# A change to a kernel

A Trainium2 kernel in raw Bass. Each change is traced through the code before it is run; then its result is given, and at the end why.

## The inputs

From the reference program:

~~~python
D_MODEL = 1024
BATCH = 1
SEQ = 512
DEPTH = 2
GRID_W = 64
Q_BLOCK = 128
HEAD_DIM = 64
EPS = 1e-6
A_HEADS = 8
A_KV_HEADS = 2
A_GROUP = A_HEADS // A_KV_HEADS
A_WIDTH = A_HEADS * HEAD_DIM
A_KV_WIDTH = A_KV_HEADS * HEAD_DIM
ROPE_THETA = 10000.0
B_WIDTH = D_MODEL // 2
B_GROUPS = 8
CONV_WIDTH = 31
EVEN_IN = A_WIDTH + 2 * A_KV_WIDTH + 2 * B_WIDTH
EVEN_MIX = A_WIDTH + B_WIDTH
C_HEADS = 8
C_HEAD_DIM = D_MODEL // (2 * C_HEADS)
C_WIDTH = 2 * C_HEADS * C_HEAD_DIM
ODD_IN = 3 * C_WIDTH
REL_BUCKETS = 32
REL_MAX_DIST = 128
MOE_GROUPS = 4
MOE_PER_GROUP = 8
MOE_EXPERTS = MOE_GROUPS * MOE_PER_GROUP
MOE_TOPK = 2
MOE_HIDDEN = 512
MOE_BLOCK = 128
N_EVEN = (DEPTH + 1) // 2
N_ODD = DEPTH // 2
kernel_name = 'hybrid_gqa_conformer_diffattn_hmoe_encoder'
_drawn_inputs = setup_inputs
def setup_inputs(seed: int = 0) -> dict:
    key = jax.random.key(seed)
    ks = jax.random.split(key, 32)
    f32 = jnp.float32
    def nrm(k, shape, scale):
        return jax.random.normal(k, shape, f32) * scale
    def gain(k, shape):
        return 1.0 + 0.02 * jax.random.normal(k, shape, f32)
    D = D_MODEL
    return {
        'x': jax.random.normal(ks[0], (BATCH, SEQ, D), f32),
        'norm_mix': gain(ks[1], (DEPTH, D)),
        'norm_ffn': gain(ks[2], (DEPTH, D)),
        'norm_final': gain(ks[3], (D,)),
        'ev_w_in': nrm(ks[4], (N_EVEN, D, EVEN_IN), D ** -0.5),
        'ev_q_norm': gain(ks[5], (N_EVEN, HEAD_DIM)),
        'ev_k_norm': gain(ks[6], (N_EVEN, HEAD_DIM)),
        'ev_conv_w': nrm(ks[7], (N_EVEN, CONV_WIDTH, B_WIDTH), CONV_WIDTH ** -0.5),
        'ev_conv_b': nrm(ks[8], (N_EVEN, B_WIDTH), 0.02),
        'ev_gn_g': gain(ks[9], (N_EVEN, B_WIDTH)),
        'ev_gn_b': nrm(ks[10], (N_EVEN, B_WIDTH), 0.02),
        'ev_w_out': nrm(ks[11], (N_EVEN, EVEN_MIX, D), EVEN_MIX ** -0.5),
        'od_w_in': nrm(ks[12], (N_ODD, D, ODD_IN), D ** -0.5),
        'od_lam_q1': nrm(ks[13], (N_ODD, C_HEAD_DIM), 0.1),
        'od_lam_k1': nrm(ks[14], (N_ODD, C_HEAD_DIM), 0.1),
        'od_lam_q2': nrm(ks[15], (N_ODD, C_HEAD_DIM), 0.1),
        'od_lam_k2': nrm(ks[16], (N_ODD, C_HEAD_DIM), 0.1),
        'od_subln': gain(ks[17], (N_ODD, 2 * C_HEAD_DIM)),
        'od_w_out': nrm(ks[18], (N_ODD, C_WIDTH, D), C_WIDTH ** -0.5),
        'rel_bias': nrm(ks[19], (REL_BUCKETS, C_HEADS), 0.5),
        'moe_w_group': nrm(ks[20], (DEPTH, D, MOE_GROUPS), D ** -0.5),
        'moe_b_group': nrm(ks[21], (DEPTH, MOE_GROUPS), 0.01),
        'moe_w_expert': nrm(ks[22], (DEPTH, D, MOE_EXPERTS), D ** -0.5),
        'moe_b_expert': nrm(ks[23], (DEPTH, MOE_EXPERTS), 0.01),
        'moe_w1': nrm(ks[24], (DEPTH, MOE_EXPERTS, D, MOE_HIDDEN), D ** -0.5),
        'moe_w3': nrm(ks[25], (DEPTH, MOE_EXPERTS, D, MOE_HIDDEN), D ** -0.5),
        'moe_w2': nrm(ks[26], (DEPTH, MOE_EXPERTS, MOE_HIDDEN, D), MOE_HIDDEN ** -0.5),
    }
def setup_inputs(seed=0):
    import zlib
    import numpy as np
    out = dict(_drawn_inputs(seed))
    spreads = {}
    factors = {'norm_final': 9.07,
     'ev_q_norm': 5.047,
     'ev_k_norm': 4.614,
     'moe_b_group': 15.189,
     'od_subln': 3.725,
     'moe_b_expert': 2.721}
    for name, (base, spread) in spreads.items():
        noise = np.random.default_rng([zlib.crc32(name.encode()), seed]).standard_normal(out[name].shape)
        drawn = base * np.exp(spread * noise) if base else spread * noise
        out[name] = __import__('jax').numpy.asarray(drawn.astype(out[name].dtype))
    for name, factor in factors.items():
        out[name] = (out[name] * factor).astype(out[name].dtype)
    return out
~~~

## The kernel

This version passes the check below. Parts that the changes do not touch are left out, as marked.

~~~python
import math
P = 128
T, D = 512, 1024
TT, KD = T // P, D // P
DEPTH = 2
HD = 64
A_HEADS, A_KV = 8, 2
A_HEADS_PER_KV = A_HEADS // A_KV
CONV_W = 31
CONV_PE = 25
C_HEADS = 8
NG, NPG, NE = 4, 8, 32
# ... lines 13 to 17 left out
SLOT = 32
NQ = P // SLOT
DQ = D // NQ
NBLK = NE + 2 * T // SLOT
NTHR = T // SLOT - 1
PIECES = 10
# ... lines 24 to 28 left out
C_COLS = {}
# ... lines 30 to 44 left out
def build(nc, x, consts, params, bucket, norm_final, ev_w_in, ev_w_out, od_w_in, od_w_out, w1, w3, w2, out):
# ... lines 46 to 52 left out
    with ctx:
        base = (nc.sbuf_base + 127) // 128 * 128
        size_of = {F32: 4, F32R: 4, BF16: 2, I32: 4, U32: 4}
        class Region:
            def __init__(self, at, size):
                self.at, self.end = at, at + size
            def take(self, name, shape, dt=F32):
                n = size_of[dt]
                for s in shape[1:]:
                    n *= s
                n = (n + 31) // 32 * 32
                t = nc.alloc_sbuf_tensor_at(name, shape, dt, offset=self.at)
                self.at += n
                assert self.at <= self.end, name
                return t
        KB = 1024
        ctx.enter_context(nc.sbuf_tensor("arena", [P, (nc.sbuf_usable_end - base) // 4 - 64], F32))
# ... lines 70 to 74 left out
        tail_at = ring_at + 144 * KB
        tail_size = nc.sbuf_usable_end - tail_at
        X = keep.take("X", [P, TT, D])
        CT = keep.take("CT", [P, C_W])
# ... lines 79 to 82 left out
        negone = keep.take("negone", [P, 1])
        iotaT = CT[:, C_COLS["ropec"][0]:C_COLS["ropec"][0] + T]
# ... lines 85 to 90 left out
        rows = Region(rows_at, 16 * KB)
        HN = rows.take("HN", [P, TT, D])
        PT = Region(rows_at, 16 * KB).take("PT", [P, 2, TT, T])
        PT0 = Region(rows_at, 16 * KB).take("PT0", [P, 2, 2, TT, P])
        ropetmp = Region(rows_at, 16 * KB).take("ropetmp", [P, TT, 640])
        mw = Region(rows_at + 8 * KB, 8 * KB)
        xg = mw.take("xg", [P, 2, DQ])
        xs = mw.take("xs", [P, DQ])
        xT = mw.take("xT", [P, KD, SLOT])
        hh = mw.take("hh", [2 * SLOT, HH])
        sgate = mw.take("sgate", [P, HH])
        yhi, ylo = mw.take("yhi", [P, DQ], F32R), mw.take("ylo", [P, DQ], F32R)
# ... lines 103 to 108 stand in the diff
            at = ring_at + 16 * KB * k if k < PIECES - 1 else small_at
            WU.append(Region(at, 16 * KB).take(f"wu_{k}", [P, KD, FH]))
            WD.append(Region(at, 16 * KB).take(f"wd_{k}", [P, FK, D]))
        hTf = Region(rows_at, 16 * KB).take("hTf", [P, KD, T])
        gfin = Region(ring_at, 4 * KB).take("gfin", [P, D])
        m0 = Region(ring_at + 32 * KB, 112 * KB)
# ... lines 115 to 136 left out
        tl = Region(tail_at, tail_size)
        bkt = tl.take("bkt", [32, REL])
        line = tl.take("line", [8, REL])
        tl = Region(tail_at, tail_size)
        P0 = tl.take("P0", [P, 2, 2, T])
        taps = Region(tail_at, tail_size).take("taps", [P, 4, T])
        tl = Region(tail_at, tail_size)
# ... lines 144 to 146 left out
        tl = Region(tail_at, tail_size)
        junk = tl.take("junk", [P, 512])
        tl = Region(tail_at, tail_size)
        HNA = tl.take("HNA", [P, 2, D])
        tl = Region(rows_at, 8 * KB)
# ... lines 152 to 191 left out
        tg = keep2.take("tg", [P, NBLK + 4, 2])
        tgc = keep2.take("tgc", [P, 2])
        blkI = keep2.take("blkI", [1, NE + 1], I32)
        nbk = keep2.take("nbk", [NE, NTHR + 3])
        nbb = keep2.take("nbb", [NE, P], BF16)
        BB = ctx.enter_context(nc.psum_tensor("bank", [P, 8, 512], F32))
        B = [BB[:, i, :] for i in range(8)]
        hh_t = B[2][:, 0:2 * SLOT], B[1][:, HH:HH + 2 * SLOT]
        hn_dram = [nc.dram_tensor(f"hn_dram{l}", (T, D), F32, kind="Internal").ap() for l in range(DEPTH)]
        line_dram = nc.dram_tensor("line_dram", (8, REL), F32, kind="Internal").ap()
        def sem(name):
            return ctx.enter_context(nc.semaphore(name))
# ... lines 204 to 210 stand in the diff
        s_gdone = sem("s_gdone")
        s_gfree = [sem("s_gfree0"), sem("s_gfree1")]
        s_last = [sem("s_last0"), sem("s_last1")]
        s_tab, s_wd, s_convd = sem("s_tab"), sem("s_wd"), sem("s_convd")
        s_cev = sem("s_cev")
        s_zsq, s_zss, s_zrs, s_zn, s_r2, s_rope = (sem(n) for n in ("s_zsq", "s_zss", "s_zrs", "s_zn", "s_r2", "s_rope"))
        s_qktr, s_qT, s_kT = sem("s_qktr"), sem("s_qT"), sem("s_kT")
        s_gmom, s_gcen, s_gsq, s_grs, s_gnr, s_gy = (sem(n) for n in ("s_gmom", "s_gcen", "s_gsq", "s_grs", "s_gnr", "s_gy"))
        s_s = [sem("s_s0"), sem("s_s1")]
        s_mx = [None, sem("s_mx1")]
        s_nmx = [sem("s_nmx0")]
        s_exp = [sem("s_exp0"), sem("s_exp1")]
        s_rs = [sem("s_rs0"), sem("s_rs1")]
        s_pn = [sem("s_pn0"), sem("s_pn1")]
        s_tr = [sem("s_tr0"), sem("s_tr1")]
        s_pt = [sem("s_pt0"), sem("s_pt1")]
        s_o = [sem("s_o0"), sem("s_o1")]
        s_cathi = [sem("s_cathi0"), sem("s_cathi1")]
        s_cat = [sem("s_cat0"), sem("s_cat1")]
        s_ps2, s_s2, s_wb = sem("s_ps2"), sem("s_s2"), [sem("s_wb0"), sem("s_wb1")]
        s_osb, s_osq, s_ms, s_on = (sem(n) for n in ("s_osb", "s_osq", "s_ms", "s_on"))
        s_hfd, s_hfps = sem("s_hfd"), sem("s_hfps")
        s_rsq, s_rln = sem("s_rsq"), sem("s_rln")
        s_var, s_pw, s_bc = (sem(n) for n in ("s_var", "s_pw", "s_bc"))
        s_ct, s_par, s_var2, s_row1 = sem("s_ct"), sem("s_par"), sem("s_var2"), sem("s_row1")
        s_mix = [sem("s_mix0"), sem("s_mix1")]
        def sems2(name):
            return [sem(f"{name}_{l}") for l in range(DEPTH)]
        s_hnst, s_lgps, s_rt, s_gexp, s_cnt, s_nb, s_bst, s_sel, s_idx, s_tabs = (
            sem(n) for n in ("s_hnst", "s_lgps", "s_rt", "s_gexp", "s_cnt", "s_nb", "s_bst",
                             "s_sel", "s_idx", "s_tabs"))
        s_piece = [sem(f"s_piece_{k}") for k in range(PIECES)]
        def slot_of(e, j):
            return (3 * e + j) % PIECES
        def expert_at(place):
            return place % NG * NPG + place // NG
# ... lines 247 to 250 left out
        s_icol, s_xtr, s_xT, s_g1, s_sg, s_h, s_htr, s_hT, s_g2, s_yev, s_sel1 = (
            sems2(n) for n in ("s_icol", "s_xtr", "s_xT", "s_g1", "s_sg", "s_h", "s_htr", "s_hT", "s_g2", "s_yev", "s_sel1"))
        s_mv = sems2("s_mv")
        s_h2, s_hT2 = sems2("s_h2"), sems2("s_hT2")
        s_tgc, s_gate = sems2("s_tgc"), sem("s_gate")
        s_sum, s_sumd, s_add, s_ylo, s_xcp = sems2("s_sum"), sems2("s_sumd"), sems2("s_add"), sems2("s_ylo"), sems2("s_xcp")
        s_mo = sems2("s_mo")
        s_xg = [sems2("s_xg_even"), sems2("s_xg_odd")]
        s_out, s_cbf = sem("s_out"), sem("s_cbf")
# ... lines 260 to 269 left out
        def load_group(sp, G, halves=range(2)):
# ... lines 271 to 306 left out
        def dense(pe, G, hi, lo, after=None, chunk=None, first=0, base=0):
# ... lines 308 to 312 left out
            for k in range(KD):
                u = 8 * G + k
                pe.wait_ge(s_ulo, u + 1)
                if chunk and (k or not first):
                    pe.wait_ge(chunk, base + max(k + 1, first))
# ... lines 318 to 344 left out
        def _(sp):
            sp.dma_start(CT[:, 0:P], consts[:, 0:P]).then_inc(s_ct, 16)
            for t in range(TT):
                sp.dma_start(X[:, t, :], x[0, t * P:t * P + P, :]).then_inc(s_x[t], 16)
# ... lines 349 to 353 left out
            def load_piece(l, e, j):
                k = slot_of(e, j)
                src = slice(expert_at(e), expert_at(e) + 1)
                if j < 2:
                    sp.dma_start(WU[k][:, :, :], (w1, w3)[j][l, src].rearrange("e (p k) f -> p (e k) f", p=P)).then_inc(s_piece[k], 16)
                else:
                    sp.dma_start(WD[k][:, :, :].rearrange("p (c a) d -> p c (a d)", c=2),
                                 w2[l, src].rearrange("e (c p a) d -> p (e c) (a d)", c=2, a=2)).then_inc(s_piece[k], 16)
            def load_last_up(l):
                for half in range(2):
                    ks = slice(half * KD // 2, (half + 1) * KD // 2)
# ... lines 365 to 370 stand in the diff
            def load_w2(l, e):
                load_piece(l, e, 2)
            for l in range(DEPTH):
                if l == 0:
# ... lines 375 to 383 left out
                    sp.dma_start(iotaT, consts[:, C_W:C_W + T]).then_inc(s_bktfin, 16)
# ... lines 385 to 392 left out
                else:
                    tot = sp.snap(sp.value_load(blkI[0:1, NE:NE + 1], min_val=NE, max_val=NBLK))
                    sp.wait_ge(s_g2[0], tot)
# ... lines 396 to 427 left out
                load_piece(l, 3, 0)
                def blocks_through(e):
                    return sp.snap(sp.value_load(blkI[0:1, e + 1:e + 2], min_val=1, max_val=NBLK))
                def refill(e):
                    down = blocks_through(e - 4) if e > 3 else None
                    up = blocks_through(e - 3)
                    if e > 3:
                        sp.wait_ge(s_g2[l], down)
                        if e < NE - 1:
                            load_piece(l, e, 0)
# ... lines 438 to 446 stand in the diff
            sp.wait_ge(s_g2[1], tot)
            sp.dma_start(gfin[:, :], norm_final.rearrange("(a d) -> a d", a=1).broadcast_to([P, D])).then_inc(s_bktfin, 16)
            sp.wait_ge(s_out, 16 * TT)
        @block.tensor
        def _(pe):
            ident = cst("ident")
            pe.wait_ge(s_ct, 16)
            def rows_to_features(l, half, t):
                pe.wait_ge(s_mix[l], TT * half + t + 1)
                bank = norm_bank(l, half, t)
                for k in range(4):
                    last = pe.transpose(bank[:, k * P:k * P + P], X[:, t, (4 * half + k) * P:(4 * half + k + 1) * P], ident)
# ... lines 459 to 466 left out
            def early_logits(l):
# ... lines 468 to 470 left out
                for t in range(TT):
                    first = hooks.get(t + 4)
# ... lines 473 to 485 left out
            def mixer0():
# ... lines 487 to 577 left out
            def mixer1():
# ... lines 579 to 641 left out
            def router(l):
                for t in range(TT):
                    rows_to_features(l, 1, t)
                for t in range(TT):
                    last = logits(l, 1, t)
                last.then_inc(s_lgps, 1)
                pe.wait_ge(s_rt, 3 * l + 3)
                pe.wait_ge(s_cbf, 3)
                for t in range(TT):
                    for u in range(t + 1):
                        last = pe.matmul(B[2][:, t * NE:t * NE + NE], cbf[:, 0 if u == t else 1, :], Mb[:, u, :],
                                         start=u == 0, stop=u == t)
                last.then_inc(s_cnt, 1)
                for t in range(TT):
                    last = pe.matmul(B[3][0:NE, 0:1], Mb[:, t, :], cbf[:, 1, 0:1], start=t == 0, stop=t == TT - 1)
                last.then_inc(s_cnt, 1)
                pe.wait_ge(s_nb, l + 1)
                pe.matmul(B[4][:, 0:NE + 1], nbb[:, :], cbf[0:NE, 2, 0:NE + 1], start=True, stop=True).then_inc(s_cnt, 1)
                pe.wait_ge(s_sel, 3 * l + 1)
                for t in range(TT):
                    row = X[:, t, :].rearrange("t (p k) -> t k p", k=KD)
                    for q in range(NQ):
                        last = pe.matmul(B[7][q * SLOT:q * SLOT + SLOT, 0:DQ].rearrange("s (a p) -> s a p", a=2), sel0[:, t, :], row[:, 2 * q:2 * q + 2, :],
                                         start=t == 0, stop=t == TT - 1)
                last.then_inc(s_idx, 1)
                pe.wait_ge(s_sel, 3 * l + 2)
                for j in range(8):
                    for q in range(NQ):
                        last = pe.matmul(B[5][q * SLOT:q * SLOT + SLOT, 0:NBLK + 4], slott[:, j, :], blksel[:, j, :], start=j == 0, stop=j == 7)
                last.then_inc(s_idx, 1)
                pe.wait_ge(s_xcp[l], 3)
                for a in range(2):
                    last = pe.transpose(B[0][:, a * P:a * P + P], xs[:, a * P:a * P + P], ident)
                last.then_inc(s_xtr[l], 1)
                pe.wait_ge(s_sel, 3 * l + 3)
                for j in range(8):
                    for q in range(NQ):
                        last = pe.matmul(B[6][q * SLOT:q * SLOT + SLOT, 0:NBLK + 4], slotv[:, j, :], blksel[:, j, :], start=j == 0, stop=j == 7)
                last.then_inc(s_idx, 1)
            def experts(l):
                pe.wait_ge(s_tabs, l + 1)
                def row_transposes(parts):
# ... lines 684 to 696 stand in the diff
                    at = slice(e, e + 1) if isinstance(i, int) else bass.ds(pe.snap(UNROLL * i + e), 1)
                    return pe.snap(pe.value_load(blkI[0:1, at], min_val=0, max_val=NBLK))
                def expert(e, b0, b1, i=0, ahead=True):
                    static = isinstance(i, int)
                    b2 = None
                    def wait_piece(j):
                        piece, count = landed(l, e, j)
                        pe.wait_ge(piece, count if static else 16 * 3 * UNROLL // PIECES * i + count)
                    with pe.Fori(b0, b1) as b:
                        final = e == NE - 1
                        if not final:
# ... lines 708 to 721 left out
                        pe.wait_ge(s_sel1[l], b + 1)
                        token_sums(0, {0: (s_add[l], 8 * b + 1)})
                        token_sums(1)
                        for a in range(2):
                            pe.wait_ge(*((s_tabs, l + 1), (s_ct, 16))[a])
                            pe.wait_ge((s_h, s_h2)[a][l], b + 1)
                            pe.transpose(hh_t[a], hh[:, a * P:a * P + P], ident[0:2 * SLOT, 0:2 * SLOT]
                                         ).then_inc(s_htr[l], 1)
                            if a == 0:
# ... lines 731 to 738 stand in the diff
                                for q in range(NQ):
# ... lines 740 to 747 stand in the diff
                    for e in range(UNROLL):
                        bounds = expert(e, *bounds, i, e < UNROLL - 1)
                rest = NE // UNROLL * UNROLL
                bounds = block_start(rest), block_start(rest + 1)
                for e in range(rest, NE):
# ... lines 753 to 776 stand in the diff
            def mixer_input(i, l, hi, ks=range(KD)):
                for k in ks:
# ... lines 779 to 805 left out
            def mixer0():
# ... lines 807 to 818 left out
                act.wait_ge(s_lam, 2)
                act.activation(lamt[:, 2:4], lamt[:, 0:2], ACT.Exp).then_inc(s_lam, 1)
# ... lines 821 to 839 left out
                def queries(j, bank):
                    act.wait_ge(s_qktr, j + 2)
                    act.activation(qT0[:, j, :], bank[:, :], ACT.Copy, scale=-HD ** -0.5).then_inc(s_qT, 1)
# ... lines 843 to 880 left out
                for c in range(4):
                    act.wait_ge(s_gy, c + 1)
# ... lines 883 to 890 stand in the diff
                for G in range(7, 12):
                    if G == 7:
# ... lines 893 to 940 left out
            def router(l):
                for t in range(TT):
                    squares(l, 1, t)
                def norm_rows(t):
                    return HNA[:, t, :] if t < 2 else HN[:, t, :]
                def store_rows(t):
                    act.wait_ge(s_hn, HN_BASE[2 * l + 1] + t + 1)
                    act.dma_start(hn_dram[l][t * P:t * P + P, :], norm_rows(t)).then_inc(s_hnst, 16)
                act.wait_ge(s_rsq, 2 * TT * (l + 1))
                act.wait_ge(s_rstd, l + 1)
                for t in range(TT):
                    if t == 2:
                        act.wait_ge(s_lgps, l + 1)
                    act.activation(norm_rows(t).rearrange("q (k p) -> q k p", k=KD), X[:, t, :].rearrange("q (p k) -> q k p", k=KD),
                                   ACT.Copy, scale=stats[:, 8 + t:9 + t]).then_inc(s_hn, 1)
                    if t >= 1:
                        store_rows(t - 1)
                store_rows(TT - 1)
                act.wait_ge(s_rt, 3 * l + 1)
                act.activation(r4[:, 8:12, :].rearrange("p a b -> p (a b)"), gd[:, :, :].rearrange("p t g -> p (t g)"), ACT.Exp).then_inc(s_gexp, 1)
                act.wait_ge(s_rt, 3 * l + 2)
                act.activation(r4[:, 5, :], r4[:, 4, :], ACT.Exp).then_inc(s_gexp, 1)
                act.wait_ge(s_hnst, 16 * TT * (l + 1))
                act.wait_ge(s_idx, 3 * l + 1)
                act.activation(xs[:, :], B[7][:, 0:DQ], ACT.Copy).then_inc(s_xcp[l], 1)
                act.activation(yhi[:, :], CT[:, 0:DQ], ACT.Copy, scale=0.0).then_inc(s_yev[l], 1)
                act.activation(ylo[:, :], CT[:, 0:DQ], ACT.Copy, scale=0.0).then_inc(s_ylo[l], 1)
            def experts(l):
                act.wait_ge(s_bst, l + 1)
                tot = act.snap(act.value_load(blkI[0:1, NE:NE + 1], min_val=NE, max_val=NBLK))
                act.wait_ge(s_xg[1][l], 16)
                act.wait_ge(s_xtr[l], 1)
                act.activation(xs[:, :], xg[:, 1, :], ACT.Copy).then_inc(s_xcp[l], 1)
                with act.Fori(0, tot) as b:
                    act.wait_ge(s_g1[l], b + 1)
                    for a in range(2):
                        act.activation(sgate[2 * SLOT:P, a * P:a * P + P], B[1][0:2 * SLOT, 0:HH].rearrange("q (p a) -> q a p", a=2)[:, a, :], ACT.Silu
                                       ).then_inc(s_sg[l], 1)
                    for a in range(2):
                        act.wait_ge(s_htr[l], 2 * b + a + 1)
                        act.activation(hT[:, :, :].rearrange("p (c a) s -> p a c s", c=2)[:, a, :, :],
                                       hh_t[a].rearrange("p (c s) -> p c s", c=2), ACT.Copy).then_inc((s_hT, s_hT2)[a][l], 1)
                    act.wait_ge(s_g2[l], b + 1)
                    act.wait_ge(s_sumd[l], b + 1)
                    act.wait_ge(s_tgc[l], b + 1)
                    act.activation(yhi[:, :], B[3][:, 0:DQ], ACT.Copy, scale=tgc[:, 1:2]).then_inc(s_yev[l], 1)
                    act.wait_ge(s_xg[0][l], 16 * ((b + 2) >> 1))
# ... lines 988 to 998 stand in the diff
        @block.vector
        def _(dve):
            def add_epsilon(i, t):
                dve.wait_ge(s_sq, TT * i + t + 1)
                dve.tensor_scalar(stats[:, 4 + t:5 + t], stats[:, t:t + 1], 1e-6, None, ALU.add).then_inc(s_var2, 1)
            def normalise_tile(i, t):
                dve.wait_ge(s_row1, TT * i + t + 1)
                if i < 2:
                    dve.tensor_scalar(HN[:, t, :], X[:, t, :], stats[:, 8 + t:9 + t], None, ALU.mult).then_inc(s_hn, 1)
                else:
# ... lines 1009 to 1016 stand in the diff
                    normalise_tile(i, t)
            def mixer_input(i, l, hi, lo, ks=range(KD)):
# ... lines 1019 to 1058 left out
            def mixer0():
# ... lines 1060 to 1070 left out
                for j in range(2):
                    dve.tensor_tensor_reduce(out=(ssum, rsum)[j][:, :], in0=lp[:, 2 * j, :], in1=lp[:, 2 * j + 1, :], scale=1.0, scalar=0.0,
                                             op0=ALU.mult, op1=ALU.add, accum_out=lamt[:, j:j + 1]).then_inc(s_lam, 1)
                splits(1)
                dve.wait_ge(s_lam, 3)
                dve.tensor_tensor(lamt[:, 4:5], lamt[:, 3:4], lamt[:, 2:3], ALU.subtract).then_inc(s_lam, 1)
                dve.wait_ge(s_lam, 4)
                dve.tensor_scalar(lamt[:, 5:6], lamt[:, 4:5], -LAM_INIT, None, ALU.add).then_inc(s_lam, 1)
                dve.tensor_scalar(lamt[:, 7:8], par("subln"), 1.0 - LAM_INIT, None, ALU.mult).then_inc(s_lam, 1)
# ... lines 1080 to 1086 left out
                def head_squares():
                    dve.wait_ge(s_zsq, 1)
                    dve.tensor_reduce(ssq[:, :], ropetmp[:, :, :].rearrange("p t (h d) -> p (t h) d", d=HD), AX, ALU.add).then_inc(s_zss, 1)
# ... lines 1090 to 1092 left out
                    dve.tensor_tensor(z3, z3, bcast(ssq[:, :], HD), ALU.mult).then_inc(s_zn, 1)
                splits(3, then={1: head_squares, 2: head_scale})
                dve.wait_ge(s_gfree[0], 8)
# ... lines 1096 to 1102 stand in the diff
                        g = gc[:, j, t, :].unsqueeze(1).broadcast_to([P, n, HD])
                        dve.tensor_tensor(v, v, g, ALU.mult).then_inc(s_zn, 1)
                dve.wait_ge(s_zn, 9)
                dve.tensor_tensor(zqk[:, :, :], zqk[:, :, :], ropetmp[:, :, :], ALU.add).then_inc(s_rope, 1)
                dve.wait_ge(s_gfree[1], 8)
                dve.wait_ge(s_line_st, 16)
                for n, w in enumerate(range(CONV_PE, CONV_W)):
                    for j in range(4):
# ... lines 1111 to 1113 left out
                        else:
                            dve.wait_ge(s_convd, 4 * (n - 1) + j + 1)
                            dve.scalar_tensor_tensor(out=taps[:, j, :], in0=hpad[:, j, w:w + T], scalar=at, in1=taps[:, j, :],
                                                     op0=ALU.mult, op1=ALU.add).then_inc(s_convd, 1)
# ... lines 1118 to 1133 left out
                for n in range(N):
                    dve.wait_ge(s_s[0], n + 1)
                    dve.tensor_reduce(nmx[:, 2 * n:2 * n + 2], BB[:, 4 + 2 * (n % 2):6 + 2 * (n % 2), :], AX, ALU.min).then_inc(s_nmx[0], 1)
# ... lines 1137 to 1152 left out
            def mixer1():
# ... lines 1154 to 1161 left out
                def difference(m):
# ... lines 1163 to 1168 left out
                    if m % TT == TT - 1:
                        h = m // TT
                        first = ssum[:, 8 * h:8 * h + 8:2]
                        dve.scalar_tensor_tensor(out=epss[:, TT * h:TT * h + TT], in0=first, scalar=1e-5, in1=first,
                                                 op0=ALU.mult, op1=ALU.mult).then_inc(s_s2, 1)
                def head_variance(h):
# ... lines 1175 to 1177 left out
                    dve.tensor_tensor(ovar[:, cols], B[7][:, 0:TT], epss[:, cols], ALU.add).then_inc(s_var, 1)
# ... lines 1179 to 1219 left out
            def router(l):
# ... lines 1221 to 1224 left out
                    ins.then_inc(s_v, 1)
                def link(ins):
# ... lines 1227 to 1233 stand in the diff
                br = par("br")[:, l * NL:(l + 1) * NL]
                dve.wait_ge(s_rstd, l + 1)
                for t in range(TT):
                    (link if t == TT - 1 else count)(dve.scalar_tensor_tensor(out=lg[:, t, :], in0=B[first + t][:, 0:NL], scalar=stats[:, 8 + t:9 + t],
                                                                              in1=br, op0=ALU.mult, op1=ALU.add))
# ... lines 1239 to 1261 left out
                dve.tensor_tensor(Mb[:, :, :], OH[:, :, 0, :], OH[:, :, 1, :], ALU.add).then_inc(s_rt, 1)
# ... lines 1263 to 1269 left out
                dve.tensor_copy(nbb[:, :], nbk[:, NTHR + 2:NTHR + 3].broadcast_to([NE, P])).then_inc(s_nb, 1)
# ... lines 1271 to 1283 left out
                dve.tensor_tensor(sel0[:, :, :], sel8[:, :, 0, :], sel8[:, :, 1, :], ALU.add).then_inc(s_sel, 1)
# ... lines 1285 to 1287 left out
                dve.tensor_copy(blkI[:, :], B[4][0:1, 0:NE + 1]).then_inc(s_bst, 1)
# ... lines 1289 to 1299 left out
                dve.tensor_tensor(idxI[:, :], B[5][:, 0:NBLK + 4], cst("gath").broadcast_to([P, NBLK + 4]), ALU.add).then_inc(s_tabs, 1)
                dve.tensor_scalar(tg[:, :, 0], B[5][:, 0:NBLK + 4], 1.0 / NQ, float(T), ALU.mult, ALU.add).then_inc(s_gate, 1)
            def experts(l):
                gain = par("nffn")[:, l * KD:l * KD + KD].rearrange("p (q a) -> p a q", a=2).unsqueeze(3).broadcast_to([P, 2, NQ, SLOT])
                def rows():
                    dve.tensor_tensor(xT[:, :, :].rearrange("p (q a) s -> p a q s", a=2),
                                      B[0][:, 0:2 * P].rearrange("p (a q s) -> p a q s", a=2, s=SLOT), gain, ALU.mult).then_inc(s_xT[l], 1)
                def add_sums(half, signal, bank=4):
                    for q in range(NQ):
                        xq = X[:, 2 * half:2 * half + 2, q * DQ:q * DQ + DQ]
                        dve.tensor_tensor(xq, B[bank + q][:, :].rearrange("p (t c) -> p t c", t=2), xq, ALU.add).then_inc(signal, 1)
                dve.wait_ge(s_xtr[l], 1)
                rows()
                dve.wait_ge(s_idx, 3 * l + 3)
# ... lines 1314 to 1339 stand in the diff
                (mixer0, mixer1)[l]()
                router(l)
                experts(l)
                combine(l)
        @block.gpsimd
# ... lines 1345 to 1351 stand in the diff
                    pool.wait_ge(s_var2, n)
                    pool.tensor_tensor(stats[:, 8 + t:9 + t], stats[:, 4 + t:5 + t], neghalf[:, 0:1], ALU.pow).then_inc(s_row1, 1)
            pool.wait_ge(s_tab, 2)
# ... lines 1355 to 1358 left out
            for j, g in enumerate(("qn", "kn")):
                pool.tensor_tensor(gc[:, j, :, :], cst("ropec").rearrange("p (t d) -> p t d", t=TT),
                                   par(g).unsqueeze(1).broadcast_to([P, TT, HD]), ALU.mult).then_inc(s_tab, 1)
# ... lines 1362 to 1364 left out
                for o in range(2):
                    pool.tensor_tensor(ov[:, :, :, o, :], sv[:, :, :, o, :], gv[:, :, 1 - o, :].unsqueeze(1).broadcast_to([P, TT, 2, 16]),
                                       ALU.mult).then_inc(s_tab, 1)
            wr = par("wr").rearrange("p (k n) -> p k n", n=NL)
            pool.tensor_tensor(wr, wr, bcast(par("nffr"), NL), ALU.mult).then_inc(s_wd, 1)
            for j in range(4):
# ... lines 1371 to 1377 stand in the diff
                    dst = ropetmp[:, t, a * HD:(a + n) * HD].rearrange("p (h g two s) -> p h g two s", g=2, two=2, s=16)
                    tab = gs[:, j, t, :].rearrange("p (g two s) -> p g two s", two=2, s=16)
# ... lines 1380 to 1383 left out
            def experts(l):
                pool.wait_ge(s_rln, l + 1)
                pool.tensor_tensor(stats[:, 8:12], stats[:, 4:8], neghalf[:, :], ALU.pow).then_inc(s_rstd, 1)
                for odd in range(2):
                    pool.memset(icol[:, odd:odd + 1], 0).then_inc(s_icol[l], 1)
                pool.wait_ge(s_icol[l], 2)
                pool.wait_ge(s_bst, l + 1)
                tot = pool.snap(pool.value_load(blkI[0:1, NE:NE + 1], min_val=NE, max_val=NBLK))
                pool.wait_ge(s_hnst, 16 * TT * (l + 1))
                pool.wait_ge(s_tabs, l + 1)
                last_row = pool.to_reg(NQ * T - 1)
                def rows_of(column, odd):
                    pool.indirect_dma_start(out=xg[:, odd, :], out_offset=None, in_=hn_dram[l].rearrange("t (q c) -> (t q) c", q=NQ),
                                            in_offset=bass.IndirectOffsetOnAxis(ap=column, axis=0),
                                            bounds_check=last_row, oob_is_err=False).then_inc(s_xg[odd][l], 16)
                def gather(b, odd):
                    nxt = b + 1 if isinstance(b, int) else pool.snap(b + 1)
                    pool.wait_ge(s_xcp[l], nxt)
                    pool.tensor_copy(icol[:, odd:odd + 1], idxI[:, b:b + 1] if isinstance(b, int) else idxI[:, bass.ds(b, 1)]).then_inc(s_icol[l], 1)
                    pool.wait_ge(s_hnst, 16 * TT * (l + 1))
                    pool.wait_ge(s_icol[l], nxt)
                    rows_of(icol[:, odd:odd + 1], odd)
                def selection(b):
                    nxt = pool.snap(b + 1)
                    pool.wait_ge(s_sel1[l], nxt)
                    pool.wait_ge(s_ylo[l], nxt)
                    pool.tensor_copy(tgc[:, :], tg[:, bass.ds(b, 1), :].rearrange("p b j -> p (b j)")).then_inc(s_tgc[l], 1)
                    pool.wait_ge(s_bktfin, 32)
                    pool.wait_ge(s_tgc[l], nxt)
                    pool.wait_ge(s_sumd[l], nxt)
                    pool.tensor_scalar(Sm[:, :], iotaT, tgc[:, 0:1], None, ALU.is_equal).then_inc(s_sel1[l], 1)
                pool.wait_ge(s_xcp[l], 2)
                rows_of(idxI[:, 1:2], 1)
                pool.wait_ge(s_bktfin, 32)
                pool.wait_ge(s_gate, 2 * l + 2)
# ... lines 1419 to 1431 stand in the diff
            experts(0)
            row_rstd(2)
            pool.wait_ge(s_tab, 2)
            pool.wait_ge(s_lam, 5)
# ... lines 1436 to 1439 left out
            for m in range(C_HEADS * TT):
                pool.wait_ge(s_exp[1], 2 * m + 2)
                pool.tensor_tensor(rsum[:, 2 * m + 1:2 * m + 2], ssum[:, 2 * m + 1:2 * m + 2], negone[:, 0:1], ALU.pow).then_inc(s_rs[1], 1)
# ... lines 1443 to 1525 left out
~~~

## The check

Each version is built for the chip and then run in the instruction-level simulator with its race detector on. The run must end, and the outputs must be finite and agree with the reference within bounds. A version can fail by a data race, a semaphore race, a deadlock, NaN or inf, wrong values, a read of memory that it has not written, or a refusal by the build. The simulator fills memory that was never written with NaN and refuses most reads of bytes that still belong to an earlier tile. The race detector takes semaphore waits and drains, with what follows from them, as order. Queue order serves between TensorE's matmuls and transposes, except in the row-tile case below; on another engine it does not order a compute instruction's write after an earlier compute instruction's read, whatever the distance. It also counts as data races, when nothing orders them, two engines on one PSUM bank and 32-partition quadrant, reads included; two matmuls from different row tiles of one tiling mode into one bank and quadrant; and two Pool instructions in which different Q7 cores both read or both write the same 16 partitions, the cores being counted from each operand's start partition. A wait on an engine's compute instruction covers its earlier compute instructions. Most reads of SBUF or PSUM bytes last written under another tensor's name are refused, padding included.

## Change 1, to the kernel above

~~~diff
--- before.py
+++ after.py
@@ -103,6 +103,8 @@
         tl = Region(tail_at + 8 * KB, tail_size - 8 * KB)
         Sm = tl.take("Sm", [P, T], F32R)
         hT = tl.take("hT", [P, FK, SLOT])
+        SmL = Region(tail_at, 8 * KB).take("SmL", [P, T], F32R)
+        tgl = tl.take("tgl", [P, 1])
         ring = Region(ring_at, 144 * KB)
         WU, WD = [], []
         for k in range(PIECES):
@@ -204,7 +206,8 @@
         s_const, s_bktfin = sem("s_const"), sem("s_bktfin")
         s_x = [sem(f"s_x_{t}") for t in range(TT)]
         s_side, s_sidecp, s_line_st = sem("s_side"), sem("s_sidecp"), sem("s_line_st")
-        s_lam, s_negone = sem("s_lam"), sem("s_negone")
+        s_lam = sem("s_lam")
+        s_lastdown = sem("s_lastdown")
         s_sq, s_rstd, s_hn, s_htps, s_hi, s_lo = (sem(n) for n in ("s_sq", "s_rstd", "s_hn", "s_htps", "s_hi", "s_lo"))
         s_raw = [sem("s_raw0"), sem("s_raw1")]
         s_uhi, s_ulo, s_used = sem("s_uhi"), sem("s_ulo"), sem("s_used")
@@ -365,6 +368,12 @@
                     for j in range(2):
                         sp.dma_start(WU[slot_of(NE - 1, j)][:, ks, :], (w1, w3)[j][l, expert_at(NE - 1)].rearrange("(p k) f -> p k f", p=P)[:, ks, :]
                                      ).then_inc(s_last[half], 16)
+            def load_last_down(l):
+                k = slot_of(NE - 1, 2)
+                for a in range(2):
+                    sp.dma_start(WD[k][:, :, :].rearrange("p (c a) d -> p c a d", c=2)[:, :, a, :],
+                                 w2[l, expert_at(NE - 1)].rearrange("(c p a) d -> p c a d", c=2, a=2)[:, :, a, :]
+                                 ).then_inc((s_lastdown, s_piece[k])[a], 16)
             def load_w13(l, e, js=(0, 1)):
                 for j in js:
                     load_piece(l, e, j)
@@ -438,9 +447,10 @@
                     sp.wait_ge(s_g1[l], up)
                     if e < NE - 1:
                         load_piece(l, e, 1)
+                        load_piece(l, e, 2)
                     else:
                         load_last_up(l)
-                    load_piece(l, e, 2)
+                        load_last_down(l)
                 for e in range(3, NE):
                     refill(e)
             tot = sp.snap(sp.value_load(blkI[0:1, NE:NE + 1], min_val=NE, max_val=NBLK))
@@ -684,13 +694,13 @@
                     for a in parts:
                         last = pe.transpose(B[0][:, a * P:a * P + P], xs[:, a * P:a * P + P], ident)
                     return last
-                def token_sums(t, waits=(), bank=4):
+                def token_sums(t, waits=(), bank=4, sel=Sm, first=True, done=True):
                     for part in (yhi, ylo):
                         for q in range(NQ):
                             if part is yhi and q in waits:
                                 pe.wait_ge(*waits[q])
-                            last = pe.matmul(B[bank + q][:, t % 2 * DQ:t % 2 * DQ + DQ], Sm[q * SLOT:q * SLOT + SLOT, t * P:t * P + P],
-                                             part[q * SLOT:q * SLOT + SLOT, :], start=part is yhi, stop=part is ylo)
+                            last = pe.matmul(B[bank + q][:, t % 2 * DQ:t % 2 * DQ + DQ], sel[q * SLOT:q * SLOT + SLOT, t * P:t * P + P],
+                                             part[q * SLOT:q * SLOT + SLOT, :], start=first and part is yhi, stop=done and part is ylo)
                     if t % 2:
                         last.then_inc((s_sum, s_sumd)[t // 2][l], 1)
                 def block_start(e, i=0):
@@ -731,8 +741,13 @@
                                 pe.wait_ge(s_xcp[l], b + 4)
                             last = row_transposes((a,))
                         last.then_inc(s_xtr[l], 1)
-                        wait_piece(2)
+                        if final:
+                            pe.wait_ge(s_lastdown, 16 * (l + 1))
+                        else:
+                            wait_piece(2)
                         for a in range(2):
+                            if final and a:
+                                wait_piece(2)
                             pe.wait_ge((s_hT, s_hT2)[a][l], b + 1)
                             for c in range(2):
                                 k = 2 * c + a
@@ -740,8 +755,8 @@
                                     last = pe.matmul(B[3][q * SLOT:q * SLOT + SLOT, 0:DQ], hT[:, k, :], WD[slot_of(e, 2)][:, k, q * DQ:q * DQ + DQ],
                                                      start=a == 0 and c == 0, stop=a == 1 and c == 1)
                         last.then_inc(s_g2[l], 1)
-                        token_sums(2, {0: (s_add[l], 8 * b + 3), 2: (s_add[l], 8 * b + 5)})
-                        token_sums(3)
+                        token_sums(2, {0: (s_add[l], 8 * b + 3), 2: (s_add[l], 8 * b + 5)}, done=not final)
+                        token_sums(3, first=not final, done=not final)
                     return b1, b2
                 with pe.Fori(0, NE // UNROLL) as i:
                     bounds = block_start(0, i), block_start(1, i)
@@ -753,24 +768,24 @@
                     bounds = expert(e, *bounds, 0, e < NE - 1)
                 tot = pe.snap(pe.value_load(blkI[0:1, NE:NE + 1], min_val=NE, max_val=NBLK))
                 pe.wait_ge(s_ylo[l], tot + 1)
-                pe.wait_ge(s_sel1[l], tot + 1)
+                pe.wait_ge(s_tab, 2 * l + 11)
                 pe.wait_ge(s_xT[l], tot + 1)
-                pe.wait_ge(s_xcp[l], tot + 4)
-                pe.wait_ge(s_xg[0][l], 16 * (tot >> 1) + 16)
-                pe.wait_ge(s_xg[1][l], 16 * (tot >> 1) + 32)
-                token_sums(0, bank=0)
-                token_sums(1, bank=0)
-                token_sums(2, {0: (s_add[l], 8 * tot + 1)})
-                token_sums(3)
+                token_sums(0, bank=0, sel=SmL)
+                token_sums(1, bank=0, sel=SmL)
+                token_sums(2, sel=SmL, first=False, done=False)
+                token_sums(3, sel=SmL, first=False)
             for l in range(DEPTH):
                 (mixer0, mixer1)[l]()
                 router(l)
                 experts(l)
         @block.scalar
         def _(act):
-            def rms(i, ready):
+            def rms(i, ready, gathered=()):
                 for t in range(TT):
                     act.wait_ge(*ready(t))
+                    if t == TT // 2:
+                        for through in gathered:
+                            act.wait_ge(*through)
                     act.activation(HN[:, t, :], X[:, t, :], ACT.Square, scale=D ** -0.5, accum_out=stats[:, t:t + 1]).then_inc(s_sq, 1)
                 if i == 0:
                     act.wait_ge(s_par, 16)
@@ -883,8 +898,8 @@
                     act.activation(hi0[:, 4 + c, :], hpad[:, c, 0:T], ACT.Copy).then_inc(s_cathi[0], 1)
                 splits(4, ks=range(4, KD))
                 last_splits(0)
-            def mixer1():
-                rms(2, lambda t: (s_mo[0], NQ * (t // 2 + 1)))
+            def mixer1(gathered):
+                rms(2, lambda t: (s_mo[0], t + 1), gathered)
                 splits(6, ks=range(4))
                 mixer_input(2, 1, hi1)
                 splits(6, ks=range(4, KD))
@@ -988,11 +1003,14 @@
                     act.wait_ge(s_xg[1][l], 16 * ((b + 3) >> 1))
                     act.wait_ge(s_xtr[l], b + 2)
                     act.activation(xs[:, :], xg[:, bass.ds(act.snap(b & 1), 1), :].rearrange("p o c -> p (o c)"), ACT.Copy).then_inc(s_xcp[l], 1)
-            for l in range(DEPTH):
-                (mixer0, mixer1)[l]()
-                router(l)
-                experts(l)
-            rms(4, lambda t: (s_mo[1], NQ * (t // 2 + 1)))
+                return (s_xcp[l], tot + 4), (s_xg[0][l], 16 * (tot >> 1) + 16), (s_xg[1][l], 16 * (tot >> 1) + 32)
+            mixer0()
+            router(0)
+            gathered = experts(0)
+            mixer1(gathered)
+            router(1)
+            gathered = experts(1)
+            rms(4, lambda t: (s_mo[1], t + 1), gathered)
             for t in range(TT):
                 act.wait_ge(s_hn, HN_BASE[4] + t + 1)
                 act.dma_start(out[0, t * P:t * P + P, :], HN[:, t, :]).then_inc(s_out, 16)
@@ -1009,8 +1027,9 @@
                     dve.wait_ge(s_bktfin, 48)
                     dve.scalar_tensor_tensor(out=HN[:, t, :], in0=X[:, t, :], scalar=stats[:, 8 + t:9 + t], in1=gfin[:, :],
                                              op0=ALU.mult, op1=ALU.mult).then_inc(s_hn, 1)
-            def normalise(i):
-                add_epsilon(i, 0)
+            def normalise(i, first=0):
+                if not first:
+                    add_epsilon(i, 0)
                 for t in range(TT):
                     if t < TT - 1:
                         add_epsilon(i, t + 1)
@@ -1096,7 +1115,7 @@
                 dve.wait_ge(s_tab, 1)
                 evacuate(3, lambda a, b: dve.tensor_tensor(hpad[:, a, 15:15 + T], b[:, :], sg0[:, a, :], ALU.mult))
                 dve.wait_ge(s_r2, 1)
-                dve.wait_ge(s_tab, 8)
+                dve.wait_ge(s_tab, 9)
                 for t in range(TT):
                     for j, (a, n) in enumerate(((0, A_HEADS), (A_HEADS, A_KV))):
                         v = rope_in[:, t, a:a + n, :]
@@ -1227,7 +1246,7 @@
                     step[0] += 1
                     ins.then_inc(s_v, 1)
                     dve.wait_ge(s_v, step[0])
-                for j, first in enumerate((s_add, s_xcp, s_xcp)):
+                for j, first in enumerate((s_add, s_xcp, s_xcp, s_sg)):
                     dve.memset(r4[:, 3, j:j + 1], 0.0).then_inc(first[l], 1)
                 dve.wait_ge(s_lgps, l + 1)
                 first = 4 - 4 * l
@@ -1314,26 +1333,36 @@
                 dve.tensor_copy(tg[:, :, 1], B[6][:, 0:NBLK + 4]).then_inc(s_gate, 1)
                 dve.wait_ge(s_bst, l + 1)
                 tot = dve.snap(dve.value_load(blkI[0:1, NE:NE + 1], min_val=NE, max_val=NBLK))
-                with dve.Fori(0, tot) as b:
+                def expert_block(n, last=False):
                     for a in range(2):
-                        dve.wait_ge(s_sg[l], 2 * b + a + 1)
+                        dve.wait_ge(s_sg[l], 2 * n + a)
                         dve.tensor_tensor(hh[:, a * P:a * P + P], B[1][2 * SLOT:P, 0:HH].rearrange("q (p a) -> q a p", a=2)[:, a, :],
                                           sgate[2 * SLOT:P, a * P:a * P + P], ALU.mult).then_inc((s_h, s_h2)[a][l], 1)
-                    dve.wait_ge(s_sum[l], b + 1)
+                    dve.wait_ge(s_sum[l], n)
                     add_sums(0, s_add[l])
-                    dve.wait_ge(s_xtr[l], b + 2)
+                    dve.wait_ge(s_xtr[l], n + 1)
                     rows()
-                    dve.wait_ge(s_yev[l], b + 2)
+                    dve.wait_ge(s_yev[l], n + 1)
                     dve.scalar_tensor_tensor(out=ylo[:, :], in0=B[3][:, 0:DQ], scalar=tgc[:, 1:2], in1=yhi[:, :].bitcast(F32),
                                              op0=ALU.mult, op1=ALU.subtract).then_inc(s_ylo[l], 1)
-                    dve.wait_ge(s_sumd[l], b + 1)
-                    add_sums(1, s_add[l])
+                    if not last:
+                        dve.wait_ge(s_sumd[l], n)
+                        add_sums(1, s_add[l])
+                def add_tile(t):
+                    xt = X[:, t, :].rearrange("p (q c) -> p q c", q=NQ)
+                    dve.tensor_tensor(xt, BB[:, 4 * (t // 2):4 * (t // 2) + 4, t % 2 * DQ:t % 2 * DQ + DQ], xt, ALU.add).then_inc(s_mo[l], 1)
+                with dve.Fori(0, tot - 1) as b:
+                    expert_block(b + 1)
+                expert_block(tot, True)
                 dve.wait_ge(s_sum[l], tot + 1)
-                add_sums(0, s_mo[l], bank=0)
+                for t in range(2):
+                    add_tile(t)
                 dve.wait_ge(s_sumd[l], tot + 1)
-                add_sums(1, s_mo[l])
+                add_tile(2)
+                add_epsilon(l + 1, 0)
+                add_tile(3)
             def combine(l):
-                normalise(l + 1)
+                normalise(l + 1, 1)
                 if l == 0:
                     splits(6, ks=range(4))
             for l in range(DEPTH):
@@ -1345,7 +1374,7 @@
         def _(pool):
             pool.memset(hpad[:, :, :], 0.0).then_inc(s_tab, 1)
             pool.memset(neghalf[:, :], -0.5).then_inc(s_tab, 1)
-            pool.memset(negone[:, :], -1.0).then_inc(s_negone, 1)
+            pool.memset(negone[:, :], -1.0).then_inc(s_tab, 1)
             def row_rstd(i):
                 for t in range(TT):
                     n = TT * (i // 2) + t + 1
@@ -1371,7 +1400,7 @@
                 pool.tensor_tensor(Wd[:, j, :, :], bcast(par("convw")[:, j * CONV_W:(j + 1) * CONV_W], 32),
                                    cst("dia32").unsqueeze(1).broadcast_to([P, CONV_W, 32]), ALU.mult).then_inc(s_wd, 1)
             pool.wait_ge(s_zn, 1)
-            pool.wait_ge(s_tab, 8)
+            pool.wait_ge(s_tab, 9)
             for t in range(TT):
                 for j, (a, n) in enumerate(((0, A_HEADS), (A_HEADS, A_KV))):
                     src = zqk[:, t, a * HD:(a + n) * HD].rearrange("p (h g two s) -> p h g two s", g=2, two=2, s=16)
@@ -1419,13 +1448,17 @@
                 pool.tensor_scalar(Sm[:, :], iotaT, neghalf[:, 0:1], None, ALU.is_equal).then_inc(s_sel1[l], 1)
                 gather(2, 0)
                 gather(3, 1)
+                final = pool.snap(tot - 1)
+                pool.tensor_copy(tgl[:, :], tg[:, bass.ds(final, 1), 0:1].rearrange("p b j -> p (b j)")).then_inc(s_tab, 1)
+                pool.wait_ge(s_tab, 2 * l + 10)
+                pool.tensor_scalar(SmL[:, :], iotaT, tgl[:, 0:1], None, ALU.is_equal).then_inc(s_tab, 1)
                 pairs = pool.snap(tot >> 1)
                 with pool.Fori(0, pairs) as i:
                     for odd in range(2):
                         selection(pool.snap(2 * i + odd))
                         gather(pool.snap(2 * i + odd + 4), odd)
                 selection(pool.snap(2 * pairs))
-            pool.wait_ge(s_negone, 1)
+            pool.wait_ge(s_tab, 3)
             for i in range(A_HEADS * TT):
                 pool.wait_ge(s_exp[0], i + 1)
                 pool.tensor_tensor(rsum[:, i:i + 1], ssum[:, i:i + 1], negone[:, 0:1], ALU.pow).then_inc(s_rs[0], 1)
~~~

### Trace

1. The hunks, in order.
 - Allocation: `SmL` [P,T] F32R, 2 KB at `tail_at`; `tgl` [P,1] after `hT`.
 - Semaphores: `s_negone` goes, `s_lastdown` comes.
 - SP: `load_last_down` splits the last expert's w2 into two DMAs, on `s_lastdown` and `s_piece[k]`; `refill` calls it.
 - PE `token_sums`: gains `sel`, `first`, `done`.
 - PE `expert`: separate waits per `a`; for `final`, tiles 2 and 3 stay open in banks 4-7.
 - PE tail: waits on `s_tab` replace `s_sel1`; waits on `s_xcp`, `s_xg` go; tiles 2, 3 accumulate.
 - ACT: `rms` takes `gathered`; `s_mo` thresholds become `t + 1`.
 - DVE: `normalise(first)`, `s_tab` 8 to 9, fourth memset on `s_sg`, last block peeled, `add_tile`.
 - Pool: `negone` signals `s_tab`; `tgl` and `SmL` are built before the pair loop.

2. Down weights. `slot_of(31, 2)` = 95 % 10 = 5. The slot's previous piece is 85, expert 28, j=1, freed by `sp.wait_ge(s_g1[l], up)` with `up = blocks_through(28)`. The old layout puts row c*256+2p+a at WD index 2c+a. The new source `"(c p a) d -> p c a d"` and destination `"p (c a) d -> p c a d"` give the same place. PE a=0 reads k=0,2, filled by the DMA on `s_lastdown`; a=1 reads k=1,3, filled by the one on `s_piece[5]`. Each semaphore gets 16 for one transfer, so `16 * (l + 1)` and the old piece count each mean one full landing. `s_g2` still follows both halves, so SP's reuse of the ring is unaffected.

3. `s_tab` counts. Three memsets give 1 (hpad), 2 (neghalf), 3 (negone). The two `gc` products give 5, and the `ov` products, two j by two o, give 9, matching the new `wait_ge(s_tab, 9)`; the old constant 8 = 2+2+4 agrees. Layer 0: `tgl` copy 10, `SmL` 11. Layer 1: 12, 13. Pool waits 10 and 12, PE waits 11 and 13. All increments are Pool's, so each threshold names one instruction. `negone` is read after `wait_ge(s_tab, 3)`, and in layer 1 later still. The semaphore total is unchanged.

4. Does `SmL` hold the right selector? At block b PE sums y of block b-1 under `Sm` of b-1; `selection(b)` writes `Sm` for b after `s_sumd` reaches b+1. The tail therefore needs the selector of block tot-1, and `final = tot - 1` indexes `tg` there. `tg[:, :, 0]` is complete by `pool.wait_ge(s_gate, 2 * l + 2)`, and `iotaT` by `s_bktfin` 32. The slice's merged dims both have size 1, giving a [P,1] scalar. The values match.

5. `SmL` shares bytes with `HNA` (8 KB at `tail_at`). Pool waits `s_hnst` >= 16*TT*(l+1) before writing, so all `HNA` stores have read them. PE reads `SmL` after `s_tab`; DVE's `s_mo` follows `s_sumd`, so later compute in mixer1 stands behind it. Whether SP prefetches into `tail_at` after `s_g2[0]` is in lines 396-427, left out; the printed lines show none. `tgl` is read only by Pool, and later users follow `row_rstd`'s `s_row1`.

6. PSUM bits in banks 4-7 for expert 31. Tile 2's yhi matmul has start true: it clears the whole 2 KiB bank's bits over the four quadrants and writes columns 0-255; ylo adds. Tile 3 has `first=False`: its columns 256-511 have clear bits, so yhi overwrites the old tile 1 data and ylo adds. The Trainium skill's page "PSUM — Partial Sum Buffer" gives this rule. Row tile q always goes to bank 4+q, so no two row tiles meet in a bank.

7. If expert 31 has two blocks, is the first one's sum lost? `last` is true only for `expert_block(tot, True)`, so DVE does `add_sums(1, ...)` for block tot-2 even though `done` is false. The next `token_sums(0)` starts afresh after `s_add` 8b+1. By the same page, on hardware stop has no effect on data and a synchronised partial read is allowed. Nothing is lost or counted twice.

8. The tail. After block tot-1, tiles 2, 3 in banks 4-7 hold block tot-2's sums. `token_sums(0, bank=0, sel=SmL)` and tile 1 touch banks 0-3 only. `token_sums(2, sel=SmL, first=False, done=False)` finds bits set and adds y of tot-1; tile 3 does likewise. DVE last read banks 4-7 in the last block's `add_sums(0)`, and PE waited for 8b+3 and 8b+5 before overwriting. The dropped 8*tot+1 wait guarded a read that no longer exists. Banks 0-3: `s_xT` tot+1 covers DVE's read of bank 0, `s_h2` the bank 1 gate reads, `s_hT2` the transposes, `s_ylo` bank 3 together with yhi.

9. DVE counts. The memset puts `s_sg` at 1; ACT's pair for b=0 gives 2 and 3. With n=1 the waits are 2 and 3; with n=tot, 2*tot and 2*tot+1, the final count. ACT reaches its first `s_sg` only behind router work that depends on later DVE instructions, so the initial increment is ordered. `r4[:, 3, 3:4]` lies within TT=4. The waits on `s_sum` n, `s_xtr` n+1, `s_yev` n+1 and `s_sumd` n equal the old ones at b=n-1. `tot` is at least 32, so the loop has trips.

10. `add_tile`: t=0 reads banks 0-3 columns 0-255, t=1 columns 256-511, t=2,3 banks 4-7. Bank q maps to X columns q*256 on, as `token_sums` writes. One PSUM input and one SBUF input is legal for VectorE. Tiles 0 and 1 are read while PE writes banks 4-7: separate banks. `s_mo` ends at 4 and ACT waits 1 to 4. `add_epsilon(1, 0)` waits `s_sq` >= 5, which ACT can give after `s_mo` = 1; no cycle arises. `normalise(l + 1, 1)` then skips tile 0, so `s_var2` counts hold.

11. The moved waits. `xg` begins at `rows_at + 8 KB`, where HN tile 2 begins. ACT waits `s_xcp` tot+4 (2 memsets, 2 initial copies, tot in the loop) and both `s_xg` totals, 1+pairs and 2+pairs DMAs, before t=2. Thus neither its own reads of `xg` nor a late gather meets the HN write. `xs`, `xT`, `hh`, `sgate`, `yhi`, `ylo` are quiet once `s_mo` reaches 3 or 4, behind `s_sumd` tot+1. HN tiles 0 and 1 end below 8 KB. Does dropping `s_sel1` expose Pool's last `Sm` write? Pool's selection of tot-1 waits `s_sumd` >= tot, after every PE read of `Sm`, and its next sharer comes behind `s_row1`. Where `idxI` lies is left out.

12. Weighing: slots, counts, selector and accumulation bits all close. The riskiest new access is the open accumulation in banks 4-7 across the last block and the tail; tile 2's `start=first and part is yhi` clears the bank, and the absence of any start before the tail keeps the sum. The remaining doubt is the hidden SP loads and the placement of `idxI`. The forecast is a pass.

Verdict before the run: it passes the check (chance of passing: 77 in 100).

### Result

The version passed the check.

## Why change 1 passed

A near version failed with a data race:

~~~text
RaceCondition: Single-core race (core 0)
WRITE(HN_56) without proper synchronization with prior op READ(xg_60) which is Activation instruction #464, but this WRITE is only synchronized with Activation instructions through #463.
Prior Instruction I-8793 : ACT Activation out=[dt.float32@xs_61_set:[[256, 128], [1, 256]]] in=[dt.float32@xg_60_set:R[Activation_tmp_8791][[512, 128], [1, 256]], 0, 1, 0] func=ActivationFunctionType.Copy  update:S[s_xcp_0]++1
[cut]
~~~

From that version to this one:

~~~diff
--- before.py
+++ after.py
@@ -1004,5 +1004,5 @@
                     act.wait_ge(s_xtr[l], b + 2)
                     act.activation(xs[:, :], xg[:, bass.ds(act.snap(b & 1), 1), :].rearrange("p o c -> p (o c)"), ACT.Copy).then_inc(s_xcp[l], 1)
-                return (s_xg[0][l], 16 * (tot >> 1) + 16), (s_xg[1][l], 16 * (tot >> 1) + 32)
+                return (s_xcp[l], tot + 4), (s_xg[0][l], 16 * (tot >> 1) + 16), (s_xg[1][l], 16 * (tot >> 1) + 32)
             mixer0()
             router(0)
~~~

The riskiest place is tile 2 of the next `rms`. HN tile 2 starts at `rows_at + 8 KB`, the same byte as `xg`. ACT's last `xs` copy reads `xg`, and ACT's later write of HN is not ordered after that read by queue order; the check states this rule.

The copy signals `s_xcp`. Two DVE memsets, two opening copies and `tot` loop copies make `tot + 4`, the returned threshold. `rms` waits for it before t = 2.

The near version returned only the two `s_xg` totals. A gather first waits `pool.wait_ge(s_xcp[l], nxt)`. Pool's last gather has index 2*pairs + 3, so it proves `s_xcp` 2*pairs + 4. That is `tot + 4` for even `tot` but `tot + 3` for odd `tot`. PE's `pe.wait_ge(s_xcp[l], b + 4)` also ends at `tot + 3`. The message fits exactly: the HN write is synchronised through #463, while the read of `xg` is #464. Odd `tot` is therefore likely in that run; its value is not printed.

Before the change, PE's tail waited for `s_xcp` `tot + 4` ahead of the sums that lead to `s_mo`. The `s_xcp` entry restores that cover on ACT.

On a chip. No chip run of this version is shown, and a pass in the simulator leaves that open.

The trace in hindsight. The forecast was right. Step 11 decided it, with the right count for `s_xcp` and both `s_xg` totals. One part of it is false: "`xs`... quiet once `s_mo` reaches 3 or 4, behind `s_sumd` tot+1". The last copy also writes `xs`, and PE's waits reach only `s_xcp` `tot + 3`; the ACT wait for `tot + 4` closes it. Step 11 also treats only odd `tot`: for even `tot` Pool's last selection is `selection(tot)`, which waits `s_sumd` `tot + 1`. Step 5 (SP loads) and step 11 (`idxI`) rested on left-out lines; the pass settles these for the simulator only.

To carry over. When a wait is moved off a tail, count how far each remaining wait reaches for both parities of a runtime trip count, and give an engine's own earlier read a semaphore wait before that engine overwrites the bytes.
